# A change to a kernel

A Trainium2 kernel in raw Bass. Each change is traced through the code before it is run; then its result is given, and at the end why.

## The inputs

From the reference program:

~~~python
D_MODEL = 1024
BATCH = 1
SEQ = 512
DEPTH = 2
A_HEADS = 4
A_DK = 128
A_DV = 128
A_KD = A_HEADS * A_DK
A_WIDTH = A_HEADS * A_DV
A_CHUNK = 64
B_Q_HEADS = 8
B_KV_HEADS = 2
B_HEAD_DIM = 64
B_WIDTH = B_Q_HEADS * B_HEAD_DIM
B_KV_WIDTH = B_KV_HEADS * B_HEAD_DIM
WINDOW = 128
ROPE_DIM = B_HEAD_DIM // 4
ROPE_THETA = 500000.0
AB_IN_WIDTH = 2 * A_KD + 2 * A_WIDTH + B_WIDTH + 2 * B_KV_WIDTH
AB_OUT_WIDTH = A_WIDTH + B_WIDTH
POOL_WINDOWS = (2, 4, 8, 16)
POOL_GROUPS = 4
POOL_GROUP = D_MODEL // POOL_GROUPS
D_FF = 2816
CONV_WIDTH = 3
N_EVEN = (DEPTH + 1) // 2
N_ODD = DEPTH // 2
ALPHA = (2.0 * DEPTH) ** 0.25
BETA = (8.0 * DEPTH) ** -0.25
LN_EPS = 1e-5
RMS_EPS = 1e-6
F32 = jnp.float32
GRID_W = 64
CTX_LEN = 256
N_EVEN_2 = (DEPTH + 1) // 2
N_ODD_2 = DEPTH // 2
EPS = 1e-6
RWKV_HEAD = 64
RWKV_HEADS = (3 * D_MODEL // 4) // RWKV_HEAD
RWKV_W = RWKV_HEADS * RWKV_HEAD
LORA_W = 64
LORA_A = 64
FOUR_GROUPS = 4
FOUR_W = D_MODEL - RWKV_W
MIX_W = RWKV_W + FOUR_W
def setup_inputs(seed=0):
    out = dict(first_inputs(seed))
    for name, value in second_inputs(seed + 1).items():
        if name != "x":
            out[name + "_2"] = value
    return out
def setup_inputs(seed=0):
    import zlib
    import numpy as np
    out = dict(_drawn_inputs(seed))
    spreads = {}
    factors = {'hgrn_norm_g': 8.0,
     'attn_sinks': 8.0,
     'pool_scale': 8.0,
     'ffn_conv_b': 7.052,
     'ev_w2_2': 5.269,
     'ev_lnx_b_2': 4.407}
    for name, (base, spread) in spreads.items():
        noise = np.random.default_rng([zlib.crc32(name.encode()), seed]).standard_normal(out[name].shape)
        drawn = base * np.exp(spread * noise) if base else spread * noise
        out[name] = __import__('jax').numpy.asarray(drawn.astype(out[name].dtype))
    for name, factor in factors.items():
        out[name] = (out[name] * factor).astype(out[name].dtype)
    return out
~~~

## The kernel

This version passes the check below. Parts that the changes do not touch are left out, as marked.

~~~python
from contextlib import ExitStack
import math
import numpy as np
import concourse.bass as bass
from concourse import mybir
F32 = mybir.dt.float32
I32 = mybir.dt.int32
ALU = mybir.AluOpType
ACT = mybir.ActivationFunctionType
AX = mybir.AxisListType
P = 128
D = 1024
DT = D // P
T = 512
TC = 256
TA = T + TC
# ... lines 17 to 22 left out
AH = 4
BH, BD = 8, 64
RT = 6
# ... lines 26 to 30 left out
CH = 128
LEVELS = 7
# ... lines 33 to 37 left out
    ("norm_pre", 16), ("norm_post", 16),
    ("mu", 20), ("rw", 9 * RT),
    ("decay", 16),
]
CONSTS = [("ident", P), ("ones", P), ("eps", 5)]
FIRST_CONSTS = [
# ... lines 44 to 50 stand in the diff
    ("ax_cos", T), ("ax_sin", T), ("swap64", P), ("incl_up", P), ("strict_low", P),
]
DFT = [("c512", 4 * T), ("s512", 4 * T), ("c256", 2 * TC), ("s256", 2 * TC), ("f64", 2 * P)]
def offsets(items):
    at, out = 0, {}
# ... lines 56 to 65 left out
def constants():
    p = np.arange(P)
    t = {}
    t["ident"] = np.eye(P)
# ... lines 70 to 72 left out
    for m in range(P):
        if m % 64 < 8:
            perm[m + 8, m] = 1
        elif m % 64 < 16:
# ... lines 77 to 82 left out
    t["type4"] = (p[:, None] % 4 == np.arange(4)[None])
    t["type2"] = (p[:, None] % 2 == np.arange(2)[None])
# ... lines 85 to 87 left out
        same = p[:, None] // n == p[None] // n
        low[:, m] = same & (p[:, None] % n >= n // 2) & (p[None] % n < n // 2)
    t["up"] = low.transpose(2, 1, 0).reshape(P, -1)
    k = np.arange(256)
    rel = p[:, None] + 128 - k[None]
    t["band"] = np.where((rel >= 0) & (rel < 128), 0.0, -1e30)
    w = np.array(POOL_WINDOWS)[:, None]
    t["pool_fix"] = np.broadcast_to((w / np.minimum(np.arange(16)[None] + 1, w)).reshape(1, -1), (P, 64))
# ... lines 96 to 102 stand in the diff
    c0, c1, cr = (np.concatenate([np.asarray(t[n], np.float32) for n, _ in group], 1) for group in (CONSTS, FIRST_CONSTS, RW_CONSTS))
    q = {"swap64": t["swap64"], "incl_up": p[:, None] <= p[None], "strict_low": p[:, None] > p[None]}
    q["dist_f"] = np.maximum(p[None] - p[:, None], 0)
    q["dist_b"] = np.maximum(p[:, None] - p[None], 0)
    q["pos1"] = np.broadcast_to(p[None] + 1, (P, P))
    q["pos1r"] = np.broadcast_to(P - p[None], (P, P))
# ... lines 109 to 113 left out
    q["ax_cos"] = np.concatenate([np.cos(ang), np.cos(ang)])
    q["ax_sin"] = np.concatenate([-np.sin(ang), np.sin(ang)])
    c2 = np.concatenate([np.asarray(q[n], np.float32) for n, _ in CONSTS2], 1)
# ... lines 117 to 127 left out
PE, DVE, ACTE, POOL = "pe_done", "dve_done", "act_done", "pool_done"
# ... lines 129 to 140 left out
        self.ps = ctx.enter_context(nc.psum_tensor("ps", [P, 8, 512], F32))
# ... lines 142 to 144 left out
    def says(self, key, *event):
        self.count[key] += 1
        self.mark(key, *event)
        return self.sems[key], 1
# ... lines 149 to 152 left out
    def mark(self, key, *event):
        if event:
            assert event not in self.events, event
            self.events[event] = (key, self.count[key])
    def when(self, *event):
        key, value = self.known.get(event, (PE, 1))
        assert value > 0, event
        return self.sems[key], value
    def now(self, key):
        return self.sems[key], self.count[key]
    def at(self, name, shape, place=None):
# ... lines 164 to 177 left out
        at, size = P_AT[name]
        return self.par[:, at + a:at + a + (size - a if n is None else n)]
    def c(self, name, a=0, n=None):
        at, size = C_AT[name]
        return self.cst[:, at + a:at + a + (size - a if n is None else n)]
    def f(self, name, a=0, n=None):
        at, size = C1_AT[name]
        return self.cst1[:, at + a:at + a + (size - a if n is None else n)]
    def r(self, name, a=0, n=None):
        at, size = R_AT[name]
        return self.rwc[:, at + a:at + a + (size - a if n is None else n)]
# ... lines 189 to 196 left out
def flat_ps(k, bank, n):
    return flat(k.ps[:, bank:bank + 2, :])[:, 0:n]
# ... lines 199 to 363 left out
def rows_dve(k, st, name, gate, sq, between, bank=lambda n: n % 4):
    v, R, XA = k.nc.vector, k.R, k.XA
    for n in range(DT):
# ... lines 367 to 370 left out
        if n == 3:
            v.wait_ge(*k.now(DVE))
            v.tensor_tensor(sq[:, 0:2, :], R[:, 0:2, :], R[:, 2:4, :], ALU.add).then_inc(*k.says(DVE, st, "half"))
        if n == 4:
            v.wait_ge(*k.when(st, "half sum"))
# ... lines 376 to 382 left out
        if n == 6:
# ... lines 384 to 386 left out
            v.tensor_tensor(sq[:, 0:2, :], sq[:, 0:2, :], sq[:, 4:6, :], ALU.add).then_inc(*k.says(DVE, st, "squares added"))
# ... lines 388 to 399 left out
def rows_hook(k, st, name, sq, kt):
    pe, ones = k.nc.tensor, k.c("ones")
    def hook(n, b, kk):
        if n == 5 and kk == 0:
            pe.wait_ge(*k.when(st, "half"))
            for j in range(2):
                mm = pe.matmul(k.ps[:, C_BANK, :], ones, sq[:, j, :], start=(j == 0), stop=(j == 1))
            mm.then_inc(*k.says(PE, st, "half sum"))
        if n == DT - 1 and kk == 3 * kt // 4:
# ... lines 409 to 412 left out
            pe.wait_ge(*k.when(st, "squares added"))
# ... lines 414 to 480 left out
    bank, s = PRODUCT_AT[j]
    return k.ps[:, 4 * (n % 2) + bank, s * HALF:(s + 1) * HALF]
def left_sums_dve(k, l, n):
    v, A, S = k.nc.vector, left_blocks(k, l, n), k.LS[n % 2]
# ... lines 485 to 489 left out
    v.tensor_tensor(S[:, 2, :, :], A[0, 0], A[1, 0], ALU.subtract).then_inc(*k.says(DVE))
    settled(k, v.tensor_tensor(S[:, 0, :, :], A[1, 0], A[1, 1], ALU.add))
    settled(k, v.tensor_tensor(S[:, 1, :, :], S[:, 0, :, :], A[0, 0], ALU.subtract))
    v.tensor_tensor(S[:, 3, :, :], A[0, 1], S[:, 1, :, :], ALU.subtract).then_inc(*k.says(DVE, "left sums", l, n))
# ... lines 494 to 502 left out
def ffn_pe(k, l):
# ... lines 504 to 506 left out
    for n in range(FT):
        g = k.slab(f"w_up{l}", n)
        A, S, R = left_blocks(k, l, n), k.LS[n % 2], k.RS4
# ... lines 510 to 556 left out
def ffn_act(k, l):
# ... lines 558 to 561 left out
    for n in range(FT):
# ... lines 563 to 565 left out
        a.copy(k.P1[:, n % 2, :], product(k, n, 1)).then_inc(*k.says(ACTE, "first product", l, n))
# ... lines 567 to 607 left out
    sums = rows_hook(k, st, name, k.down_sq, FT)
# ... lines 609 to 637 left out
NCH = T // CH
# ... lines 639 to 647 left out
        mm = pe.matmul(k.ps[:, bank, :], wv[:, kk, (i % 2) * P:(i % 2 + 1) * P], k.H[:, kk, 0:T], start=(kk == 0), stop=(kk == DT - 1))
# ... lines 649 to 651 left out
def ab_tile_act(k, tile, bank):
    a = k.nc.scalar
    a.wait_ge(*k.when("ab mm", tile))
    a.copy(k.Z[:, Z_OF[tile], :], k.ps[:, bank, :]).then_inc(*k.says(ACTE, "ab kept", tile))
def window_values_pe(k, bank):
# ... lines 657 to 661 left out
    mm.then_inc(*k.says(PE, "window values mm"))
    k.mark(PE, "slab used", g)
def window_values_act(k, bank):
    a = k.nc.scalar
    a.wait_ge(*k.when("window values mm"))
    a.copy(k.VB[:].rearrange("p t n -> p (t n)"), k.ps[:, bank, :]).then_inc(*k.says(ACTE, "window values"))
# ... lines 668 to 674 left out
        mm = pe.matmul(k.ps[:, 4 + t, 0:256], k.H[:, kk, t * P:(t + 1) * P], wv[:, kk, :], start=(kk == 0), stop=(kk == DT - 1))
# ... lines 676 to 691 left out
    raw, lb, one = k.p("lb_raw"), k.lbs[:, 0, :], k.lbs[:, 1, :]
# ... lines 693 to 753 left out
def level_gaps_dve(k, m):
    v, E = k.nc.vector, k.E[m % 2]
    half = 1 << m
# ... lines 757 to 769 left out
def level_kept_dve(k, m):
    v = k.nc.vector
    v.wait_ge(*k.when("level mm", m))
    scores = k.ps[:, 0:AH, :].rearrange("p h (c t) -> p (h c) t", t=CH)
    out = k.ATT[:].rearrange("p h (c t) -> p (h c) t", t=CH)
    mask = (k.f("up", m * P, P) if m < LEVELS else k.c("ident")).unsqueeze(1).broadcast_to([P, AH * NCH, CH])
# ... lines 776 to 826 left out
        rows, bank = slice(64 * r, 64 * r + 64), 4 + 2 * r
# ... lines 828 to 831 left out
def block_turn_pe(k, b):
    pe, e0 = k.nc.tensor, key_start(b) // P
    S = k.SM[b % 2]
# ... lines 835 to 840 left out
        bank = 4 + 2 * r
# ... lines 842 to 849 left out
        rows, bank = slice(64 * r, 64 * r + 64), 4 + 2 * r
# ... lines 851 to 856 left out
def block_maximum_dve(k, b):
    v, ks = k.nc.vector, key_start(b)
    w = 256 - ks
    S = k.SM[b % 2]
# ... lines 861 to 879 left out
    S, st = k.SM[b % 2], k.stats[:, b % 2, :, :]
# ... lines 881 to 893 left out
        v.tensor_scalar(k.DG[:, g, :], k.c("ident"), den[:, g:g + 1], None, ALU.mult).then_inc(*k.says(DVE))
# ... lines 895 to 898 left out
        bank = 4 + 2 * r
# ... lines 900 to 906 left out
        rows, bank = slice(64 * r, 64 * r + 64), 4 + 2 * r
        a.wait_ge(*k.when("attention mm", b, r))
        at = T + (b % 2) * P
# ... lines 910 to 979 left out
        mm = pe.matmul(o, k.VA[:, c, h * P:(h + 1) * P], k.ATT[:, h, c * CH:(c + 1) * CH], start=True, stop=(c == 0))
# ... lines 981 to 985 left out
    at = slice(c * CH, (c + 1) * CH)
# ... lines 987 to 1017 left out
        v.tensor_tensor(k.H[:, h, 0:T], k.E[1][:, h, :], k.B[:, h, :], ALU.mult).then_inc(*k.says(DVE, "mixed", h))
def mixer1_pe(k):
    pe = k.nc.tensor
    for j, bank in enumerate((0, 1, 4, 5)):
# ... lines 1022 to 1166 left out
def ab_out_pe(k):
    pe, st = k.nc.tensor, ("norm", 0, 0)
    sums = rows_hook(k, st, "ab_out", k.sq, DT)
# ... lines 1170 to 1182 left out
    for s in range(2):
        for kk in range(4):
            if s == 0:
                pe.wait_ge(*k.when("mixed", kk))
# ... lines 1187 to 1278 left out
    mm = pe.matmul(k.ps[:, MEAN_BANK, :], ones, k.R[:, r, :], start=(n == 0), stop=(n == DT - 1))
# ... lines 1280 to 1282 left out
    mm = pe.matmul(k.ps[:, SQUARE_BANK, :], ones, k.pool_sq[:, r, :], start=(n == 0), stop=(n == DT - 1))
# ... lines 1284 to 1365 left out
    mm = pe.matmul(k.ps[:, PRE_BANK, :], k.c("ones"), (k.sq, k.sq2)[layer][:, kk, :], start=(kk == 0), stop=(kk == DT - 1))
# ... lines 1367 to 1404 left out
def out_rstd_act(k, st, parts, bank=OUT_BANK):
# ... lines 1406 to 1427 left out
        mm = k.nc.tensor.matmul(k.ps[:, 2 * (n % 2) + b, 0:tn], wv[:, kk, (n % 2) * P:(n % 2 + 1) * P], k.O[:, kk, t0:t0 + tn],
                                start=(start and kk == depth[0]), stop=(stop and kk == depth[-1]))
    return mm
def last_head_pe(k):
# ... lines 1432 to 1436 left out
    pe.wait_ge(*k.when("out added", p))
# ... lines 1438 to 1443 left out
def even_out_pe(k):
    pe, st, ones = k.nc.tensor, EVEN_POST, k.c("ones")
    pe.wait_ge(*k.when("head done", RT - 1))
    for n in range(DT):
# ... lines 1448 to 1450 left out
        for b in range(2):
            if n < 2:
                mm = even_out_part_pe(k, n, b, (RT - 1,), False, True)
            elif n == DT - 1 and b == 1:
                even_out_part_pe(k, n, b, range(5), True, False)
                pe.wait_ge(*k.when(st, "squares added", 5))
# ... lines 1457 to 1547 left out
CK = 64
NK = TA // CK
NU = 2 * NK
SLOTS = 32
# ... lines 1552 to 1562 left out
def half(h):
    return slice(64 * h, 64 * h + 64)
# ... lines 1565 to 1570 left out
def mix_dve(k, out, pc, pl, s, *event):
# ... lines 1572 to 1582 left out
    more(ol[:, :-GRID_W], pl[:, GRID_W:], 4).then_inc(*k.says(DVE, "mixed", *event))
# ... lines 1584 to 1597 left out
        mm = k.nc.tensor.matmul(k.ps[:, bank + n, 0:tn], lhsT, rhs[:, t0:t0 + tn], start=True, stop=True)
# ... lines 1599 to 1648 left out
def walk_ready_dve(k):
# ... lines 1650 to 1652 left out
    for b in range(2):
        v.tensor_copy(k.TT[:, :, 32 * b:32 * b + 1], k.r("ident64")[:, 32 * b:32 * b + 1].unsqueeze(1).broadcast_to([P, NU, 1])).then_inc(*k.says(DVE))
    v.memset(k.ZH[:], 0.0).then_inc(*k.says(DVE, "rwkv ready"))
def even_in_act(k):
    a = k.nc.scalar
    for j in range(2):
        a.wait_ge(*k.when("tile", f"FOUR{j}"))
        a.copy(k.FOUR[:, j, 0:TC], k.ps[:, 4 + 2 * j, 0:TC]).then_inc(*k.says(ACTE))
        a.copy(k.FOUR[:, j, TC:TA], k.ps[:, 5 + 2 * j, :]).then_inc(*k.says(ACTE, "four", j))
    a.wait_ge(*k.when("mixed", "WL"))
# ... lines 1663 to 1674 left out
    at, n = F_AT[name]
# ... lines 1676 to 1706 left out
def channel_dft_act(k):
    a = k.nc.scalar
    for t in range(TA // P):
        a.wait_ge(*k.when("channel dft", t))
        a.copy(k.PQ[:, t, :, :], k.ps[:, t % 2, :].rearrange("p (a n) -> p a n", a=2)).then_inc(*k.says(ACTE, "channel dft kept", t))
def time_dft_act(k):
    act = k.nc.scalar
    for a in range(2):
        for b, (c, s, t0, tn, u0) in enumerate(FPARTS):
            act.wait_ge(*k.when("time dft", a, b))
            act.copy(k.O[:, RT + a, t0:t0 + tn], k.ps[:, b, 0:tn]).then_inc(*k.says(ACTE, "fourier", a, b))
def lora_bank(q, what, d):
    if q == 0:
        return {"decay": (0, 6), "rate": (2, 0)}[what][d]
    return {"decay": (2, 4), "rate": (6, 0)}[what][d]
def lora_free_pe(k, q, what, d):
    pe = k.nc.tensor
    if q == 0:
# ... lines 1725 to 1731 stand in the diff
        pe.wait_ge(*k.when("bonus", q - 1))
    elif q > 1:
        pe.wait_ge(*k.when("head centred", q - 2))
def lora_pe(k, q):
    k.nc.tensor.wait_ge(*k.when("w2a2", q))
    for j, (what, src) in enumerate((("decay", k.WL), ("rate", k.AL))):
        for d in range(2):
            lora_free_pe(k, q, what, d)
            wide_mm(k, lora_bank(q, what, d), k.ws[half(d), j, :], src[half(d), :], what + " mm", q, d)
def lora_act(k, q):
    a = k.nc.scalar
    for what, to_of, name, w in (("decay", k.LW, "decay sigmoid", 0), ("rate", k.A, "rate", 2)):
        for d in range(2):
            a.wait_ge(*k.when(what + " mm", q, d))
            if q:
                a.wait_ge(*k.when("end of operands", q - 1))
                a.wait_ge(*k.when("by token mm", q - 1, 5))
            for to, at in TOKENS[d]:
                ins = a.activation(to_of[:, d, to], flat_ps(k, lora_bank(q, what, d), TA)[:, at], ACT.Sigmoid, bias=rw(k, q, w + d))
# ... lines 1751 to 1777 left out
    key_squares_pe(k, q)
    pe.wait_ge(*k.when("rate", q, 0))
    tile_pe(k, f"v{q}", 6)
def last_tiles_pe(k):
    pe = k.nc.tensor
# ... lines 1783 to 1789 stand in the diff
    F, LW, AR, G = k.F[:, d, :], k.LW[:, d, :], k.AR[q % 2][:, d, :, :, :], k.GS[:, d, :]
    v.wait_ge(*k.when("decay sigmoid", q, d))
    if q:
        v.wait_ge(*k.when("by token mm", q - 1, 5))
    settled(k, v.tensor_tensor_scan(F, k.r("scan64"), LW, 0.0, ALU.mult, ALU.add))
    mid, end = by_chunk(F)[:, :, 31:32], by_chunk(F)[:, :, CK - 1:CK]
    v.tensor_tensor(G.unsqueeze(2), end, mid, ALU.subtract).then_inc(*k.says(DVE))
    settled(k, v.tensor_tensor(AR[:, :, 1, :], by_chunk(F), mid.broadcast_to([P, NK, CK]), ALU.subtract))
    v.tensor_tensor(G[:, 0:NK - 1].unsqueeze(2), G[:, 0:NK - 1].unsqueeze(2), mid[:, 1:NK, :], ALU.add).then_inc(*k.says(DVE))
    v.tensor_tensor(AR[:, :, 0, :], AR[:, :, 1, :], by_chunk(LW), ALU.subtract).then_inc(*k.says(DVE, "decay sums", q, d))
def decays_act(k, q, d):
    a, AR = k.nc.scalar, k.AR[q % 2][:, d, :, :, :]
    a.wait_ge(*k.when("decay sums", q, d))
    a.activation(k.EC[:, q % 2, d, :], k.GS[:, d, :], ACT.Exp, scale=-DECAY).then_inc(*k.says(ACTE))
    a.activation(by_chunk(k.LW[:, d, :]), AR[:, :, 1, :], ACT.Exp, scale=DECAY).then_inc(*k.says(ACTE))
    a.activation(AR[:, :, 0, :], AR[:, :, 0, :], ACT.Exp, scale=-DECAY).then_inc(*k.says(ACTE))
    settled_act(k, a.activation(AR[:, :, 1, :], AR[:, :, 1, :], ACT.Exp, scale=-DECAY), "decays", q, d)
def mix_keys_dve(k, q):
# ... lines 1808 to 1811 left out
    v.tensor_scalar(k.KK[:], k.SRC[1], rw(k, q, 4), None, ALU.mult).then_inc(*k.says(DVE, "keys scaled", q))
# ... lines 1813 to 1818 left out
def key_squares_pe(k, q):
    pe = k.nc.tensor
    pe.wait_ge(*k.when("key square", q))
    pe.wait_ge(*k.when("mixed", "k", q))
    wide_mm(k, 2, k.r("blk64"), k.KS, "key squares mm", q)
def key_square_act(k, q):
    a = k.nc.scalar
    a.wait_ge(*k.when("keys scaled", q))
# ... lines 1827 to 1829 left out
def key_floor_act(k, q):
    a = k.nc.scalar
    a.wait_ge(*k.when("key squares mm", q))
    a.activation(k.KS[:], flat_ps(k, 2, TA), ACT.Relu, bias=k.c("eps", 3, 1)).then_inc(*k.says(ACTE, "key squares", q))
# ... lines 1834 to 1838 left out
def both_norms_act(k, q):
# ... lines 1840 to 1842 left out
    a.activation(k.SQ[:], flat_ps(k, 0, TA), ACT.Ln, bias=k.c("eps", 2, 1), scale=1.0 / 64).then_inc(*k.says(ACTE, "head variance read", p))
# ... lines 1844 to 1847 left out
def operands_dve(k, q):
    v = k.nc.vector
    KK, KS, r, k0 = k.KK, k.KS, k.SRC[0], k.SRC[1]
    for d in range(2):
        F, A = k.F[:, d, :], k.A[:, d, :]
        v.wait_ge(*k.when("rate", q, d))
        v.wait_ge(*k.when("decays", q, d))
        settled(k, v.tensor_scalar(F, A, rw(k, q, 5), k.KA1[:, q:q + 1], ALU.mult, ALU.add))
        for to, at in TOKENS[d]:
            v.tensor_tensor(F[:, to], F[:, to], k0[:, at], ALU.mult).then_inc(*k.says(DVE))
    v.wait_ge(*k.when("key norm", q))
    settled(k, v.tensor_tensor(KK[:], KK[:], KS[:], ALU.mult))
    for to, at in TOKENS[1]:
        v.tensor_tensor(KS[:, at], k.F[:, 0, at], k.F[:, 1, to], ALU.add).then_inc(*k.says(DVE))
    v.wait_ge(*k.now(DVE))
    for d in range(2):
        F, A, LW, AR = k.F[:, d, :], k.A[:, d, :], k.LW[:, d, :], k.AR[q % 2][:, d, :, :, :]
        for to, at in TOKENS[d]:
            v.scalar_tensor_tensor(A[:, to], A[:, to], -1.0, KK[:, at], ALU.mult, ALU.mult).then_inc(*k.says(DVE))
        v.tensor_tensor(F, F, LW, ALU.mult).then_inc(*k.says(DVE))
        v.wait_ge(*k.now(DVE))
        v.tensor_tensor(A, A, LW, ALU.mult).then_inc(*k.says(DVE))
        for to, at in TOKENS[d]:
            cs = slice(to.start // CK, to.stop // CK)
            v.tensor_tensor(AR[:, cs, 0, :], AR[:, cs, 0, :], by_chunk(KK[:, at]), ALU.mult).then_inc(*k.says(DVE))
            v.tensor_tensor(AR[:, cs, 1, :], AR[:, cs, 1, :], by_chunk(r[:, at]), ALU.mult).then_inc(*k.says(DVE))
        k.mark(DVE, "operands", q, d)
# ... lines 1875 to 1962 stand in the diff
            q = quarter(h, b)
            a.copy(lanes[q, u0:u1, :], k.SC[q, u0:u1, 0, 32 * b + 1:32 * b + 32]).then_inc(*k.says(ACTE, "gathered", p, n, h, b))
    k.mark(ACTE, "gathered", p, n)
def inverse_turn_dve(k, p):
    v = k.nc.vector
# ... lines 1968 to 1970 left out
def inverse_head_dve(k, p):
# ... lines 1972 to 1974 left out
    for i in range(1, 16):
        tmp = k.tmp[:, 0:2 * i * i].rearrange("p (b c j) -> p b c j", b=2, c=i)
        row = N2[:, :, 32 * i:33 * i].unsqueeze(2).broadcast_to([P, 2, i, i])
        settled(k, v.tensor_tensor(tmp, row, square[:, :, 0:i, 0:i], ALU.mult))
        settled(k, v.tensor_reduce(square[:, :, 0:i, i], tmp, AX.X, ALU.add))
def inverse_tail_dve(k, p):
# ... lines 1981 to 1984 left out
        row = k.XN[:, 32 * i:33 * i].unsqueeze(1).broadcast_to([P, 16, i])
        settled(k, v.tensor_tensor(tmp, row, below[:, 0:16, 0:i], ALU.mult))
        settled(k, v.tensor_reduce(below[:, 0:16, i], tmp, AX.X, ALU.add))
    v.transpose(k.GT[:].rearrange("p (i s) -> p i s", s=SLOTS), k.XT[:, 0:1024].rearrange("p (c i) -> p i c", i=32)[:, 1:32, :])\
        .then_inc(*k.says(DVE, "inverse turned", p))
    for h in range(2):
        q = quarter(h, 0)
        v.transpose(k.TC[q, :], k.XT[q, 0:1024]).then_inc(*k.says(DVE, "inverse back", p, h))
def spread_act(k, p):
# ... lines 1994 to 1996 left out
    a.wait_ge(*k.when("inverse turned", p))
    lanes = k.GT[:].rearrange("p (t s) -> p s t", s=SLOTS)
    for h in range(2):
        for b in range(2):
            q = quarter(h, b)
            a.copy(k.TT[q, :, 32 * b + 1:32 * b + 32], lanes[q, 0:NU, :]).then_inc(*k.says(ACTE, "spread", p, h, b))
    k.mark(ACTE, "spread", p)
def combine_pe(k, p):
    pe = k.nc.tensor
    back = k.TC[:].rearrange("p (c s) -> p c s", s=SLOTS)
    pe.wait_ge(*k.when("inverse back", p, 1))
    pe.wait_ge(*(k.when("head variance read", p - 1) if p else k.when("four gate", 1)))
    for u in range(NU):
        for h in range(2):
            mm = pe.matmul(k.ps[half(h), u // 16, (u % 16) * 32:(u % 16 + 1) * 32], k.SC[half(h), u, 0, :], back[half(h), :, u], start=True, stop=True)
        if u == 15:
            mm.then_inc(*k.says(PE, "half product", p, 0))
    mm.then_inc(*k.says(PE, "half product", p, 1))
    pe.wait_ge(*k.when("spread", p))
    pe.wait_ge(*(k.when("key squares", p + 1) if p + 1 < RT else k.when("head gate", p)))
    for u in range(NU):
        if u % 15 == 0:
            pe.wait_ge(*k.when("half product kept", p, u // 15))
        for h in range(2):
            mm = pe.matmul(k.ps[half(h), 2 + u // 16, (u % 16) * 32:(u % 16 + 1) * 32],
                           k.ZH[half(h), 32 * u:32 * u + 64], k.TT[half(h), u, 32:64], start=True, stop=True)
# ... lines 2023 to 2025 left out
def combine_act(k, p):
    a = k.nc.scalar
    for n, (u0, un) in enumerate(((0, 16), (16, 8))):
        a.wait_ge(*k.when("half product", p, n))
        for h in range(2):
            q = quarter(h, 1)
            ins = a.copy(k.ZH[q, 32 * u0:32 * (u0 + un)], k.ps[q, n, 0:32 * un])
            ins.then_inc(*k.says(ACTE, "half product kept", p, n, h))
        k.mark(ACTE, "half product kept", p, n)
    for n, (u0, un) in enumerate(((0, 16), (16, 8))):
        a.wait_ge(*k.when("corner", p, n))
        for h in range(2):
            q = quarter(h, 0)
            ins = a.copy(k.TT[q, u0:u0 + un, 32:64], k.ps[q, 2 + n, 0:32 * un].rearrange("p (u t) -> p u t", t=32))
            ins.then_inc(*k.says(ACTE, "corner kept", p, n, h))
        k.mark(ACTE, "corner kept", p, n)
# ... lines 2042 to 2109 stand in the diff
def walk_act(k, p):
    a = k.nc.scalar
    for c in range(NK):
        for d in range(2):
            a.wait_ge(*k.when("rhs", p, d, c))
            a.copy(k.PB[:, d, :], k.ps[:, chain_bank(d, c, "rhs"), 0:CK]).then_inc(*k.says(ACTE, "rhs kept", p, d, c))
        for d in range(2):
            a.wait_ge(*k.when("solved", p, d, c))
            a.copy(k.SC[:, NK * d + c, 0, :], k.ps[:, chain_bank(d, c, "solved"), 2 * CK:3 * CK]).then_inc(*k.says(ACTE, "solved kept", p, d, c))
        for d in range(2):
            if c + 1 < NK:
                a.wait_ge(*k.when("state mm", p, d, c + 1))
                a.mul(k.SC[:, NK * d + c, 2, :], k.ps[:, chain_bank(d, c, "state"), CK:2 * CK], k.EC[:, p % 2, d, c:c + 1])\
                    .then_inc(*k.says(ACTE, "state", p, d, c + 1))
def out_added_dve(k, p):
    v, O = k.nc.vector, k.O[:, p, :]
    v.wait_ge(*k.when("chunk out", p, 0, NK - 1))
    settled(k, v.tensor_tensor(O, O, flat_ps(k, 4, TA), ALU.add))
    v.wait_ge(*k.when("chunk out", p, 1, NK - 1))
    for to, at in TOKENS[1]:
        ins = v.tensor_tensor(O[:, at], O[:, at], flat_ps(k, 6, TA)[:, to], ALU.add)
        ins.then_inc(*k.says(DVE, "out added", p, to.start))
    k.mark(DVE, "out added", p)
def head_mean_pe(k, p):
# ... lines 2134 to 2140 stand in the diff
    v.wait_ge(*k.when("head mean", p))
    v.scalar_tensor_tensor(O, flat_ps(k, 4 if p == RT - 1 else 0, TA), -1.0 / 64, O, ALU.mult, ALU.add).then_inc(*k.says(DVE, "head centred", p))
def head_square_act(k, p):
    a = k.nc.scalar
    a.wait_ge(*k.when("head centred", p))
    a.wait_ge(*(k.when("head done", p - 1) if p else k.when("fourier gated", 1)))
    a.activation(k.SQ[:], k.O[:, p, :], ACT.Square).then_inc(*k.says(ACTE, "head squares", p))
def head_gate_act(k, p):
    a, bank, to = k.nc.scalar, 2 if p == RT - 1 else 0, gate_home(k, p)
# ... lines 2150 to 2152 left out
    else:
        a.wait_ge(*k.when("end of operands", p))
# ... lines 2155 to 2311 left out
def axial_dve(k, what, X, t0, j):
# ... lines 2313 to 2318 left out
    v.tensor_tensor(x, x, rot, ALU.add).then_inc(*k.says(DVE, *what, "turned", j))
# ... lines 2320 to 2388 left out
        mm = pe.matmul(k.ps[:, 3 + 4 * (u % 2), 0:256], k.H[:, kk, t * P:(t + 1) * P], wv[:, kk, :], start=(kk == 0), stop=(kk == DT - 1))
# ... lines 2390 to 2392 left out
def value_unit_act(k, u):
    a, s, t = k.nc.scalar, u // NC, u % NC
    a.wait_ge(*k.when("value unit", u))
    a.copy(k.V[:, t, s * 256:(s + 1) * 256], k.ps[:, 3 + 4 * (u % 2), 0:256]).then_inc(*k.says(ACTE, "value kept", u))
def c2(k, name, a=0, n=None):
    at, size = C2_AT[name]
# ... lines 2399 to 2433 left out
        b.bank = 4 * n
# ... lines 2435 to 2444 left out
def retention_scores_pe(k, h):
# ... lines 2446 to 2449 left out
    pe.wait_ge(*k.when("od", "k", "turned", RH - 1))
    for c in range(NC):
        mm = pe.transpose(k.ps[:, b.bank + c // 4, (c % 4) * P:(c % 4 + 1) * P], k.Kr[:, h, c * P:(c + 1) * P], k.c("ident"))
    mm.then_inc(*k.says(PE, "keys turned", h))
    for c in range(NL):
        mm = pe.matmul(k.ps[:, b.bank + 2, c * P:(c + 1) * P], k.Kr[:, h, TC + c * P:TC + (c + 1) * P], k.Q[:, h, c * P:(c + 1) * P], start=True, stop=True)
    mm.then_inc(*k.says(PE, "retention scores", h))
def retention_scores_dve(k, h):
    v, b = k.nc.vector, k.heads[h % 2]
    ps = flat_ps(k, b.bank, TA).rearrange("p (c t) -> p c t", t=P)
    if h == 1:
        v.wait_ge(*k.when("latents out", 1))
    v.wait_ge(*k.when("keys turned", h))
# ... lines 2463 to 2468 left out
    v.wait_ge(*k.when("retention scores", h))
    v.tensor_tensor(b.ATT[:], k.ps[:, b.bank + 2, :].rearrange("p (c t) -> p c t", c=NL), k.DD[:, h, :].unsqueeze(1).broadcast_to([P, NL, P]), ALU.mult).then_inc(*k.says(DVE))
    for d in range(2):
        v.tensor_tensor(b.QX[:, d, :].rearrange("p (c t) -> p c t", t=CH), k.Q[:, h, :].rearrange("p (c t) -> p c t", t=CH),
                        k.XI[:, d, h, :].unsqueeze(1).broadcast_to([P, NL, P]), ALU.mult).then_inc(*k.says(DVE))
def retention_states_pe(k, h):
    pe, b = k.nc.tensor, k.heads[h % 2]
    pe.wait_ge(*k.when("keys decayed", h))
# ... lines 2477 to 2500 left out
        mm = pe.matmul(o, b.R[:, 1, NL - 1 - c, :], b.QX[:, 1, a], start=False, stop=True)
# ... lines 2502 to 2578 left out
def odd_out_pe(k):
# ... lines 2580 to 2594 left out
    for n in range(3, DT):
# ... lines 2596 to 2599 left out
        for kk in range(DT):
            if n == DT - 1 and kk == 5:
                pe.wait_ge(*k.when(st, "squares added", 5))
# ... lines 2603 to 2610 left out
def lay_memory(k):
# ... lines 2612 to 2622 left out
    k.VT = k.at("V64", [P, 2, NK, CK], ring + NSLOT * SLOT2)
# ... lines 2624 to 2643 left out
    k.S = k.at("S", [P, NCH - 1, AH, P])
# ... lines 2645 to 2665 left out
    k.AR = [k.at("AR0", [P, 2, NK, 2, CK]), k.at("AR1", [P, 2, NK, 2, CK], xa)]
# ... lines 2667 to 2677 left out
    k.LW, k.A = k.at("LW", [P, 2, TA]), k.at("A", [P, 2, TA])
    k.F, k.KK, k.KS = k.at("F", [P, 2, TA]), k.at("KK", [P, TA]), k.at("KS", [P, TA])
    keys, lanes = k.at("keys", [P, TA]), k.top
    rv = k.at("queries_values", [P, 2, TA])
    k.SRC = [rv[:, 0, :], keys[:], rv[:, 1, :]]
# ... lines 2683 to 2685 left out
    k.SC = k.at("SC", [P, NU, 4, CK])
    k.TOK = k.at("TOK", [P, NU, 2, CK])
# ... lines 2688 to 2696 left out
    k.Kr, values = k.at("Kr", [P, RH, TA]), k.top
# ... lines 2698 to 2830 left out
def slabs(w, cols, tiles=2):
# ... lines 2832 to 2905 left out
~~~

## The check

Each version is built for the chip and then run in the instruction-level simulator with its race detector on. The run must end, and the outputs must be finite and agree with the reference within bounds. A version can fail by a data race, a semaphore race, a deadlock, NaN or inf, wrong values, a read of memory that it has not written, or a refusal by the build. The simulator fills memory that was never written with NaN and refuses most reads of bytes that still belong to an earlier tile.

## Change 1, to the kernel above

~~~diff
--- before.py
+++ after.py
@@ -44,7 +44,7 @@
     ("rope_perm", P), ("inv_freq", 1), ("rope_sign", 1), ("up", LEVELS * P), ("band", 256), ("pool_fix", 4 * 16), ("scan_reset", T),
 ]
 RW_CONSTS = [
-    ("blk64", P), ("type4", 4), ("type2", 2), ("scan64", TA), ("mask256", 256), ("ident64", 64), ("flip64", 64),
+    ("blk64", P), ("type4", 4), ("type2", 2), ("scan64", TA), ("mask128", 128), ("ident64", 64), ("flip64", 64),
 ]
 CONSTS2 = [
     ("dist_f", P), ("dist_b", P), ("pos1", P), ("pos1r", P), ("zpos", 2),
@@ -96,7 +96,7 @@
     t["scan_reset"] = np.broadcast_to((np.arange(T) % CH != 0)[None], (P, T))
     t["scan64"] = np.broadcast_to((np.arange(TA) % 64 != 0)[None], (P, TA))
     s, t64 = p[:, None] % 64, np.arange(64)[None]
-    t["mask256"] = np.concatenate([s < t64, s <= t64, s < t64, s <= t64], 1)
+    t["mask128"] = np.concatenate([s < t64, s <= t64], 1)
     t["ident64"] = s == t64
     t["flip64"] = s == 63 - t64
     t["eps"] = np.broadcast_to(np.array([[LN_EPS, EPS, GN_EPS, -1e-24, 1e-24]]), (P, 5))
@@ -1725,7 +1725,7 @@
         pe.wait_ge(*{("decay", 0): k.when("tanh"), ("decay", 1): k.when("four", 1),
                      ("rate", 0): k.when("mixed", "AL"), ("rate", 1): k.when("decay sigmoid", 0, 0)}[what, d])
     elif (what, d) == ("decay", 0):
-        pe.wait_ge(*k.when("masked", q - 1, 1, 5))
+        pe.wait_ge(*k.when("masked", q - 1, 1, 2))
     elif (what, d) == ("decay", 1):
         pe.wait_ge(*k.when("by token", q - 1, 5))
     elif (what, d) == ("rate", 0):
@@ -1783,7 +1783,7 @@
     pe.wait_ge(*k.when("head centred", RT - 2))
     tile_pe(k, f"g{RT - 2}", 0)
     head_variance_pe(k, RT - 2)
-    pe.wait_ge(*k.when("masked", RT - 1, 1, 5))
+    pe.wait_ge(*k.when("masked", RT - 1, 1, 2))
     tile_pe(k, f"g{RT - 1}", 2)
 def decay_sums_dve(k, q, d):
     v = k.nc.vector
@@ -1875,88 +1875,118 @@
     k.mark(DVE, "end of operands", q)
 def bonus_products_dve(k, q):
     k.nc.vector.scalar_tensor_tensor(k.KS[:], k.SRC[0], rw(k, q, 6), k.KS[:], ALU.mult, ALU.mult).then_inc(*k.says(DVE, "bonus products", q))
+def scores_group_pe(k, q, d, i):
+    pe, n = k.nc.tensor, 3 * d + i
+    if n >= 2:
+        pe.wait_ge(*k.when("masked", q, (n - 2) // 3, (n - 2) % 3))
+    for j in range(4):
+        c = 4 * i + j
+        at = slice(c * CK, (c + 1) * CK)
+        for bank, keys, side in ((2 * (n % 2), k.A, 0), (2 * (n % 2) + 1, k.F, 1)):
+            for h in range(2):
+                rhs = k.AR[q % 2][half(h), d, c, :, :].rearrange("p a t -> p (a t)")
+                mm = pe.matmul(k.ps[half(h ^ side), bank, j * 128:(j + 1) * 128], keys[half(h), d, at], rhs, start=True, stop=True)
+    mm.then_inc(*k.says(PE, "scores", q, d, i))
+def token_pe(k, u, a):
+    pe, ident = k.nc.tensor, k.r("ident64")
+    d, c = divmod(u, NK)
+    at = slice(c * CK, (c + 1) * CK)
+    for h in range(2):
+        if a:
+            mm = pe.matmul(k.ps[half(h), 5, (u % 8) * CK:(u % 8 + 1) * CK], k.A[half(h), d, at], ident[half(h), :], start=True, stop=True)
+        else:
+            mm = pe.matmul(k.ps[half(1 - h), 4, (u % 8) * CK:(u % 8 + 1) * CK], k.F[half(h), d, at], ident[half(h), :], start=True, stop=True)
+    return mm
+def value_turned_pe(k, c):
+    for h in range(2):
+        mm = k.nc.tensor.matmul(k.ps[half(1 - h), 6 + c // 8, (c % 8) * CK:(c % 8 + 1) * CK], k.SRC[2][half(h), c * CK:(c + 1) * CK],
+                                k.r("ident64")[half(h), :], start=True, stop=True)
+    return mm
+def value_flipped_pe(k, c):
+    other = 3 - c if c < 4 else 15 - c
+    for h in range(2):
+        mm = k.nc.tensor.matmul(k.ps[half(h), 6 + c // 8, (c % 8) * CK:(c % 8 + 1) * CK], k.r("flip64")[half(h), :], k.VT[half(h), 0, other, :],
+                                start=True, stop=True)
+    return mm
 def scores_pe(k, q):
-    pe, ident = k.nc.tensor, k.r("ident64")
-    val = k.SRC[2]
+    pe = k.nc.tensor
     if q == 0:
         pe.wait_ge(*k.when("fourier", 1, 1))
         pe.wait_ge(*k.when("key squares", 0))
-    for d in range(2):
-        pe.wait_ge(*k.when("operands", q, d))
-        for i in range(NK // 2):
-            n = 6 * d + i
-            if n >= 4:
-                pe.wait_ge(*k.when("masked", q, (n - 4) // 6, (n - 4) % 6))
-            for j in range(2):
-                c = 2 * i + j
-                at = slice(c * CK, (c + 1) * CK)
-                for h in range(2):
-                    rhs = k.AR[q % 2][half(h), d, c, :, :].rearrange("p a t -> p (a t)")
-                    pe.matmul(k.ps[half(h), n % 4, j * 256:j * 256 + 128], k.A[half(h), d, at], rhs, start=True, stop=True)
-                for h in range(2):
-                    rhs = k.AR[q % 2][half(h), d, c, :, :].rearrange("p a t -> p (a t)")
-                    mm = pe.matmul(k.ps[half(h), n % 4, j * 256 + 128:j * 256 + 256], k.F[half(h), d, at], rhs, start=True, stop=True)
-            mm.then_inc(*k.says(PE, "scores", q, d, i))
-        if d == 1:
+    pe.wait_ge(*k.when("operands", q, 0))
+    scores_group_pe(k, q, 0, 0)
+    scores_group_pe(k, q, 0, 1)
+    pe.wait_ge(*(k.when("out added", q - 1) if q else k.when("mixed", "v", q)))
+    for c in range(NK):
+        turned = value_turned_pe(k, c)
+        if c < 8:
+            mm = token_pe(k, c, 1)
+        if c == 7:
+            mm.then_inc(*k.says(PE, "by token mm", q, 0))
+    turned.then_inc(*k.says(PE, "values turned", q))
+    scores_group_pe(k, q, 0, 2)
+    pe.wait_ge(*k.when("values", q))
+    for c in range(NK):
+        flipped = value_flipped_pe(k, c)
+        if c < 8:
+            mm = token_pe(k, c, 0)
+        if c == 7:
+            mm.then_inc(*k.says(PE, "by token mm", q, 1))
+    flipped.then_inc(*k.says(PE, "values flipped", q))
+    pe.wait_ge(*k.when("operands", q, 1))
+    scores_group_pe(k, q, 1, 0)
+    scores_group_pe(k, q, 1, 1)
+    for g in range(1, 3):
+        pe.wait_ge(*k.when("by token", q, 2 * g - 1))
+        for u in range(8 * g, 8 * g + 8):
+            kept = token_pe(k, u, 1)
+            mm = token_pe(k, u, 0)
+        kept.then_inc(*k.says(PE, "by token mm", q, 2 * g))
+        mm.then_inc(*k.says(PE, "by token mm", q, 2 * g + 1))
+        if g == 1:
+            scores_group_pe(k, q, 1, 2)
             pe.wait_ge(*k.when("values back", q))
             pe.wait_ge(*k.when("bonus products", q))
             wide_mm(k, 6, k.r("blk64"), k.KS, "bonus mm", q)
-        if d == 0:
-            pe.wait_ge(*(k.when("out added", q - 1) if q else k.when("mixed", "v", q)))
-            for c in range(NK):
-                for h in range(2):
-                    mm = pe.matmul(k.ps[half(h), 6 + c // 8, (c % 8) * CK:(c % 8 + 1) * CK], val[half(h), c * CK:(c + 1) * CK], ident[half(h), :], start=True, stop=True)
-            mm.then_inc(*k.says(PE, "values turned", q))
-        for g in range(3 * d, 3 * d + 3):
-            if g >= 2:
-                pe.wait_ge(*k.when("by token", q, g - 2))
-            for j in range(4):
-                c = (4 * g + j) % NK
-                at = slice(c * CK, (c + 1) * CK)
-                for h in range(2):
-                    pe.matmul(k.ps[half(h), 4 + g % 2, j * 128:j * 128 + 64], k.F[half(h), d, at], ident[half(h), :], start=True, stop=True)
-                for h in range(2):
-                    mm = pe.matmul(k.ps[half(h), 4 + g % 2, j * 128 + 64:j * 128 + 128], k.A[half(h), d, at], ident[half(h), :], start=True, stop=True)
-            mm.then_inc(*k.says(PE, "by token mm", q, g))
-        if d == 0:
-            pe.wait_ge(*k.when("values", q))
-            for c in range(NK):
-                other = 3 - c if c < 4 else 15 - c
-                for h in range(2):
-                    mm = pe.matmul(k.ps[half(h), 6 + c // 8, (c % 8) * CK:(c % 8 + 1) * CK], k.r("flip64")[half(h), :], k.VT[half(h), 0, other, :], start=True, stop=True)
-            mm.then_inc(*k.says(PE, "values flipped", q))
 def masks_dve(k, q, d):
     v = k.nc.vector
-    mask = k.r("mask256").rearrange("p (a t) -> p a t", a=4).unsqueeze(1).broadcast_to([P, 2, 4, CK])
-    for i in range(NK // 2):
-        n, u = 6 * d + i, NK * d + 2 * i
+    mask = k.r("mask128").rearrange("p (a t) -> p a t", a=2).unsqueeze(1).broadcast_to([P, 4, 2, CK])
+    for i in range(3):
+        n, u = 3 * d + i, NK * d + 4 * i
         v.wait_ge(*k.when("scores", q, d, i))
-        v.tensor_tensor(k.SC[:, u:u + 2, :, :], k.ps[:, n % 4, :].rearrange("p (u a t) -> p u a t", u=2, a=4), mask, ALU.mult)\
+        v.tensor_tensor(k.SC[:, u:u + 4, 0:2, :], k.ps[:, 2 * (n % 2), :].rearrange("p (u a t) -> p u a t", u=4, a=2), mask, ALU.mult)\
+            .then_inc(*k.says(DVE, "masked keys", q, d, i))
+        v.tensor_tensor(k.SC[:, u:u + 4, 2:4, :], k.ps[:, 2 * (n % 2) + 1, :].rearrange("p (u a t) -> p u a t", u=4, a=2), mask, ALU.mult)\
             .then_inc(*k.says(DVE, "masked", q, d, i))
 def bonus_dve(k, q):
     v = k.nc.vector
     v.wait_ge(*k.when("bonus mm", q))
     v.tensor_tensor(k.O[:, q, :], flat_ps(k, 6, TA), k.SRC[2], ALU.mult).then_inc(*k.says(DVE, "bonus", q))
-GATHERS = ((0, 5, 0, 12), (1, 3, 12, 20), (1, 5, 20, 24))
+GATHERS = ((0, 2, 0, 12), (1, 1, 12, 20), (1, 2, 20, 24))
+def token_act(k, q, g):
+    a, u = k.nc.scalar, 8 * (g // 2)
+    a.wait_ge(*k.when("by token mm", q, g))
+    a.copy(k.TOK[:, u:u + 8, 1 - g % 2, :], k.ps[:, 5 - g % 2, :].rearrange("p (u i) -> p u i", u=8)).then_inc(*k.says(ACTE, "by token", q, g))
 def scores_act(k, q):
     a = k.nc.scalar
     a.wait_ge(*k.when("values turned", q))
     a.copy(k.VT[:, 0, :, :].rearrange("p c i -> p (c i)"), flat_ps(k, 6, TA)).then_inc(*k.says(ACTE, "values", q))
-    for g in range(6):
-        a.wait_ge(*k.when("by token mm", q, g))
-        a.copy(k.TOK[:, 4 * g:4 * g + 4, :, :].rearrange("p u a i -> p (u a i)"), k.ps[:, 4 + g % 2, :]).then_inc(*k.says(ACTE, "by token", q, g))
-        if g == 2:
-            a.wait_ge(*k.when("values flipped", q))
-            a.copy(k.VT[:, 1, :, :].rearrange("p c i -> p (c i)"), flat_ps(k, 6, TA)).then_inc(*k.says(ACTE, "values back", q))
-            gather_act(k, q, 0)
-        elif g == 4:
-            gather_act(k, q, 1)
+    token_act(k, q, 0)
+    token_act(k, q, 1)
+    a.wait_ge(*k.when("values flipped", q))
+    a.copy(k.VT[:, 1, :, :].rearrange("p c i -> p (c i)"), flat_ps(k, 6, TA)).then_inc(*k.says(ACTE, "values back", q))
+    gather_act(k, q, 0)
+    token_act(k, q, 2)
+    token_act(k, q, 3)
+    gather_act(k, q, 1)
+    token_act(k, q, 4)
+    token_act(k, q, 5)
     gather_act(k, q, 2)
 def gather_act(k, p, n):
     a, (d, i, u0, u1) = k.nc.scalar, GATHERS[n]
     if p == 0 and n == 0:
         a.wait_ge(*k.when("lanes cleared"))
-    a.wait_ge(*k.when("masked", p, d, i))
+    a.wait_ge(*k.when("masked keys", p, d, i))
     lanes = k.GT[:].rearrange("p (t s) -> p s t", s=SLOTS)
     for h in range(2):
         for b in range(2):
@@ -2042,68 +2072,96 @@
 def chain_bank(d, c, what):
     x = c % 2
     return 2 * d + {"rhs": x, "solved": 1 - x, "state": x}[what]
+def chunk_ps(k, h, d, c):
+    return k.ps[half(h), 4 + 2 * d + c // 8, (c % 8) * CK:(c % 8 + 1) * CK]
+def out_values_pe(k, p, d, c):
+    if c:
+        k.nc.tensor.wait_ge(*k.when("chunk out", p, d, c - 1))
+    for h in range(2):
+        mm = k.nc.tensor.matmul(chunk_ps(k, h, d, c), k.VT[half(1 - h), d, c, :], k.SC[half(1 - h), NK * d + c, 3, :], start=True, stop=False)
+    mm.then_inc(*k.says(PE, "out values", p, d, c))
 def out_pe(k, p, d, c):
     pe, u = k.nc.tensor, NK * d + c
-    for h in range(2):
-        o = k.ps[half(h), 4 + 2 * d + c // 8, (c % 8) * CK:(c % 8 + 1) * CK]
-        pe.matmul(o, k.VT[half(h), d, c, :], k.SC[half(h), u, 3, :], start=True, stop=False)
+    pe.wait_ge(*k.when("out values", p, d, c))
     if c:
         for h in range(2):
-            o = k.ps[half(h), 4 + 2 * d + c // 8, (c % 8) * CK:(c % 8 + 1) * CK]
-            pe.matmul(o, k.SC[half(h), u - 1, 2, :], k.AR[p % 2][half(h), d, c, 1, :], start=False, stop=False)
+            pe.matmul(chunk_ps(k, h, d, c), k.SC[half(h), u - 1, 2, :], k.AR[p % 2][half(h), d, c, 1, :], start=False, stop=False)
     for h in range(2):
-        o = k.ps[half(h), 4 + 2 * d + c // 8, (c % 8) * CK:(c % 8 + 1) * CK]
-        mm = pe.matmul(o, k.SC[half(h), u, 0, :], k.SC[half(h), u, 1, :], start=False, stop=True)
+        mm = pe.matmul(chunk_ps(k, h, d, c), k.SC[half(h), u, 0, :], k.SC[half(h), u, 1, :], start=False, stop=True)
     mm.then_inc(*k.says(PE, "chunk out", p, d, c))
-def walk_inputs_pe(k, p, d, c):
-    pe, ident = k.nc.tensor, k.r("ident64")
+def rhs_values_pe(k, p, d, c):
     for h in range(2):
-        pe.matmul(k.ps[half(h), chain_bank(d, c, "state"), CK:2 * CK], k.TOK[half(h), NK * d + c, 0, :], k.VT[half(h), d, c, :], start=True, stop=False)
-    if c:
-        for h in range(2):
-            pe.matmul(k.ps[half(h), chain_bank(d, c, "state"), CK:2 * CK], ident[half(h), :], k.SC[half(h), NK * d + c - 1, 2, :], start=False, stop=False)
+        mm = k.nc.tensor.matmul(k.ps[half(h), chain_bank(d, c, "rhs"), 0:CK], k.SC[half(1 - h), NK * d + c, 2, :], k.VT[half(1 - h), d, c, :],
+                                start=True, stop=(c == 0))
+    mm.then_inc(*k.says(PE, "rhs values", p, d, c))
+    if c == 0:
+        k.mark(PE, "rhs", p, d, 0)
+def state_values_pe(k, p, d, c):
+    for h in range(2):
+        mm = k.nc.tensor.matmul(k.ps[half(h), chain_bank(d, c, "state"), CK:2 * CK], k.TOK[half(1 - h), NK * d + c, 0, :], k.VT[half(1 - h), d, c, :],
+                                start=True, stop=False)
+    mm.then_inc(*k.says(PE, "state values", p, d, c))
+def state_kept_pe(k, p, d, c):
+    k.nc.tensor.wait_ge(*k.when("state values", p, d, c))
+    for h in range(2):
+        k.nc.tensor.matmul(k.ps[half(h), chain_bank(d, c, "state"), CK:2 * CK], k.r("ident64")[half(h), :], k.SC[half(h), NK * d + c - 1, 2, :],
+                           start=False, stop=False)
 def walk_pe(k, p):
     pe = k.nc.tensor
     pe.wait_ge(*k.when("corner kept", p, 1))
     pe.wait_ge(*k.when("values back", p))
     pe.wait_ge(*k.when("by token", p, 5))
     for d in range(2):
-        for h in range(2):
-            mm = pe.matmul(k.ps[half(h), chain_bank(d, 0, "rhs"), 0:CK], k.SC[half(h), NK * d, 2, :], k.VT[half(h), d, 0, :], start=True, stop=True)
-        mm.then_inc(*k.says(PE, "rhs", p, d, 0))
+        rhs_values_pe(k, p, d, 0)
     for c in range(NK):
         if c:
             for d in range(2):
+                pe.wait_ge(*k.when("rhs values", p, d, c))
                 pe.wait_ge(*k.when("state", p, d, c))
                 for h in range(2):
                     mm = pe.matmul(k.ps[half(h), chain_bank(d, c, "rhs"), 0:CK], k.AR[p % 2][half(h), d, c, 0, :], k.SC[half(h), NK * d + c - 1, 2, :],
                                    start=False, stop=True)
                 mm.then_inc(*k.says(PE, "rhs", p, d, c))
-            if c == 1 and p + 1 < RT:
+        if c == 1:
+            if p + 1 < RT:
                 pe.wait_ge(*k.when("mixed", "r", p + 1))
+            out_values_pe(k, p, 0, 0)
+        elif c:
             out_pe(k, p, 0, c - 1)
         for d in range(2):
             pe.wait_ge(*k.when("rhs kept", p, d, c))
             for h in range(2):
                 mm = pe.matmul(k.ps[half(h), chain_bank(d, c, "solved"), 2 * CK:3 * CK], k.TT[half(h), NK * d + c, :], k.PB[half(h), d, :], start=True, stop=True)
             mm.then_inc(*k.says(PE, "solved", p, d, c))
+        if c == 1:
+            out_pe(k, p, 0, 0)
         if c + 1 < NK:
             for d in range(2):
-                walk_inputs_pe(k, p, d, c)
+                state_values_pe(k, p, d, c)
+        if c:
+            out_values_pe(k, p, 0, c)
+        if c == 1:
+            if p + 1 < RT:
+                pe.wait_ge(*k.when("mixed", "v", p + 1))
+            out_values_pe(k, p, 1, 0)
+        if c + 1 < NK:
             for d in range(2):
+                if c:
+                    state_kept_pe(k, p, d, c)
+            for d in range(2):
+                pe.wait_ge(*k.when("state values", p, d, c))
                 pe.wait_ge(*k.when("solved kept", p, d, c))
                 for h in range(2):
                     mm = pe.matmul(k.ps[half(h), chain_bank(d, c, "state"), CK:2 * CK], k.TOK[half(h), NK * d + c, 1, :], k.SC[half(h), NK * d + c, 0, :],
                                    start=False, stop=True)
                 mm.then_inc(*k.says(PE, "state mm", p, d, c + 1))
         if c:
-            if c == 1 and p + 1 < RT:
-                pe.wait_ge(*k.when("mixed", "v", p + 1))
             out_pe(k, p, 1, c - 1)
         if c + 1 < NK:
             for d in range(2):
-                for h in range(2):
-                    pe.matmul(k.ps[half(h), chain_bank(d, c + 1, "rhs"), 0:CK], k.SC[half(h), NK * d + c + 1, 2, :], k.VT[half(h), d, c + 1, :], start=True, stop=False)
+                rhs_values_pe(k, p, d, c + 1)
+        if c:
+            out_values_pe(k, p, 1, c)
     for d in range(2):
         pe.wait_ge(*k.when("solved kept", p, d, NK - 1))
         out_pe(k, p, d, NK - 1)
@@ -2134,7 +2192,7 @@
     pe = k.nc.tensor
     pe.wait_ge(*k.when("out added", p))
     if p + 1 < RT:
-        pe.wait_ge(*k.when("masked", p + 1, 1, 5))
+        pe.wait_ge(*k.when("masked", p + 1, 1, 2))
     wide_mm(k, 0, k.r("blk64"), k.O[:, p, :], "head mean", p)
 def head_centred_dve(k, p):
     v, O = k.nc.vector, k.O[:, p, :]
~~~

### Trace

1. Hunks in order.
- `mask256` becomes `mask128` (128 columns of `rwc`, two blocks).
- `lora_free_pe`, `last_tiles_pe`, `head_mean_pe`: `("masked", .., 1, 5)` becomes `(.., 1, 2)`.
- `scores_pe`: six groups of four chunks; A products go to bank 2*(n%2), F products to the next bank in the opposite 64 partitions. A tokens use bank 5, F tokens bank 4 (opposite half). Values use banks 6/7, turned into the opposite half.
- `masks_dve`: two writes a group into `SC` slots 0:2 and 2:4, with new event "masked keys". `GATHERS` is renumbered; `token_act` and `scores_act` are new orders.
- Walk: separate `out_values_pe`, `rhs_values_pe`, `state_values_pe`, each with its own PE event, and `state_kept_pe`, which waits for "state values".

2. Shapes. A bank of 512 holds `u=4, a=2, t=64`, and j*128 runs 0..384. `mask128` viewed as [P,2,64] broadcasts to [P,4,2,64], equal to `SC[:, u:u+4, 0:2, :]`. The old mask repeated the pair (s<t, s<=t), so both slot pairs get the same mask as before. u is 12d+4i: 0,4,8,12,16,20, which covers 24. `rwc` shrinks by 512 bytes a partition. Each mask op has one PSUM input. Closed.

3. Do the swapped halves stay consistent? F scores: row h goes to `half(h ^ 1)`, so slots 2,3 hold head h in half 1-h. Token F (slot 0 of `TOK`, since 1-g%2 = 0 for odd g, bank 5-1 = 4) goes to half 1-h. Token A (even g, slot 1, bank 5) stays in half h. Values are turned to half 1-h; the flip keeps the half, so `VT[:,1]` is also swapped. Readers:
- `rhs_values_pe`: `SC[half(1 - h), .., 2]` with `VT[half(1 - h)]`, out half h.
- `state_values_pe`: `TOK[half(1 - h), .., 0]` with the same `VT` half.
- `out_values_pe`: slot 3 with the same `VT` half.
- State, solved and slot 1 operands remain at half h.

Operands share their partitions in each matmul, with row and column starts at 0 or 64, as the Trainium skill requires for tile positions. All heads match.

4. Does a row-tile change hit one bank and quadrant in flight? The Trainium skill's PSUM page says TensorE writes from different row tiles into one bank × quadrant collide. The swap makes values matmuls (row 1-h) share an output with row-h matmuls, so each switch needs a wait.
- rhs: row 1-h values, then `pe.wait_ge(*k.when("rhs values", p, d, c))`, then row h.
- state at c=0: `state_mm` waits "state values" itself. At c≥1 `state_kept_pe` waits first.
- out: `out_pe` waits "out values"; the next `out_values_pe` waits "chunk out" c-1.
- `rhs_values_pe(c+1)` writes bank 2d+1-x, last written by solved(c), row h; "solved kept" for both d was waited above it.
- `state_values_pe(c)` writes bank 2d+x, last written by rhs(c); "rhs kept" was waited for both d.
- solved(c) in bank 2d+1-x follows the state from c-1, whose "state" event was waited before rhs(c).

All switches are covered.

5. Same test in `scores_pe`. Banks 0 and 2 always map row h to half h; banks 1 and 3 always map row h to half 1-h, so groups agree. Bank 1 and 3 after a walk: the last writer is rhs(11) (x=1), row h, completed through "rhs kept". Banks 0 and 2 end with solved(11), waited as "solved kept". Turned (row h, half 1-h) to flipped (row h, half h) in banks 6/7: "values" lies between. Flipped to the full-row bonus matmul: "values back" lies between. Tokens in bank 4 after walk outputs: "out added" lies between. Lora in banks 2/3, 4/5 and 6/7 waits masked, by token 5 and bonus. Closed.

6. Accumulation bits. `start=True` clears a bank's quadrants. In banks 4..7 only one chunk group is open per bank and quadrant, since `out_values_pe(c)` waits chunk c-1. In banks 0..3, rhs(c) is finished and read before the state(c) start clears the bank; rhs(c+1) opens in the other bank after solved(c) was read. No open partial sum is cleared.

7. Walk trips. c=0: rhs comes from values alone, with `k.mark(PE, "rhs", p, d, 0)` on the same count; solved, state values, state mm, rhs values 1. c=1: out values (0,0), solved, out (0,0), state values, out values (0,1), wait "mixed v", out values (1,0), state, out (1,0), rhs values 2, out values (1,1). c=6: out (0,5), then out values (0,6), out (1,5), out values (1,6). c=11: out (.,10), out values (.,11); the tail does out (.,11). Every PE self-wait names an event issued earlier. The "mixed r" wait still precedes bank 4 and "mixed v" precedes bank 6. "mixed v" now precedes the state mm of c=1. The previous order already blocked every later walk step there; only a waiter on state 2 could form a cycle, and `walk_act` is the printed one.

8. PSUM hazards against readers. Group n≥2 waits masked n-2: n=2 waits (0,0), n=3 (0,1), n=4 (0,2), n=5 (1,0). "masked" is the second write, after both banks of the pair were read. The last "masked" (1,2) therefore frees all four banks for the three renamed waits. Tokens of g=1 wait by token 1, g=2 by token 3; each is the later of the pair, so both banks are free.

9. Does a gather that waits only "masked keys" leave slots 2,3 unordered for the walk? `gather_act` reads only slot 0, covered by `u0:u1` = 0:12 after (0,2), 12:20 after (1,1), 20:24 after (1,2). The walk reads slots 2,3 later. `combine_pe` waits "inverse back", a higher count of the same DVE semaphore, produced from the gathered lanes after the masks; the count includes "masked" (1,2). Ordered.

10. Overwriting of operands: `lora_act` and `decay_sums_dve` wait "by token mm" q-1, 5, which is now the last PE instruction of `scores_pe`, after all score groups and the bonus. In the g loop `kept` precedes `mm` in program order and its increment is counted first, so the counts match execution. In the first loop "by token mm" 0 is taken at c=7 and "values turned" at c=11, also in order.

11. Deadlock. ACT: values, tokens 0,1, values back, gather 0, tokens 2,3, gather 1, tokens 4,5, gather 2. PE issues score (0,2) before "values", and (1,1) before tokens 2,3, so gather 0 and gather 1 are reachable. (1,2) waits masked (1,0), whose score is issued. Does PE's "out added" wait stand before score (0,2), where it formerly stood after all d=0 groups? Yes. If DVE ran `masks_dve(q, 0)` before `out_added_dve(q - 1)`, mask (0,2) would wait for a score that PE issues only after "out added". The DVE call order is left out, so this stays unsettled; the printed lines show no cycle.

12. Forecast. The riskiest new access is the row-tile switch within one accumulated bank and quadrant, closed by the "rhs values", "state values", "out values" and "chunk out" waits. The halves agree at every reader and the renumbered events cover their banks. What remains is the unseen DVE order of step 11. The forecast is a pass.

Verdict before the run: it passes the check (chance of passing: 83 in 100).

### Result

The version passed the check.

## Why change 1 passed

A near version failed with a data race:

~~~text
PsumBankConflict: PSUM bank conflict (core 0): PE WRITE(ps) and the earlier PE WRITE(ps) both use PSUM bank 4, partitions 0-31, and nothing orders them: the earlier instruction is PE instruction #2901 and engine PE is only synchronized with PE instructions through #2896. PSUM collision: two Tensor Engine matmuls from different row tiles (stationary operands at SBUF partitions 0 and 64, tiling mode 64x64) write the same PSUM bank quadrant (partitions 0-63 and 0-63) without ordering. The PE array runs different row tiles of one tiling mode concurrently; on trn2 this is NRT error 1004 (PSUM_COLLISION) at 4 or more fp32 columns per matmul and silently wrong sums at 1-2 columns.
[cut]
~~~

From that version to this one:

~~~diff
--- before.py
+++ after.py
@@ -2076,4 +2076,6 @@
     return k.ps[half(h), 4 + 2 * d + c // 8, (c % 8) * CK:(c % 8 + 1) * CK]
 def out_values_pe(k, p, d, c):
+    if c:
+        k.nc.tensor.wait_ge(*k.when("chunk out", p, d, c - 1))
     for h in range(2):
         mm = k.nc.tensor.matmul(chunk_ps(k, h, d, c), k.VT[half(1 - h), d, c, :], k.SC[half(1 - h), NK * d + c, 3, :], start=True, stop=False)
~~~

The change turns values, F tokens and F scores into the opposite 64 partitions, so `out_values_pe` multiplies from `half(1 - h)` into `chunk_ps` half h, while `out_pe` multiplies from `half(h)` into the same half. Both write bank `4 + 2 * d + c // 8`, so consecutive matmuls come from different row tiles. The PSUM skill page states the rule: two TensorE writes from different row tiles of one tiling mode into one bank × quadrant must be synchronised, since the array may run them together.

The place most easily broken is `out_values_pe(k, p, d, c)` following `out_pe(k, p, d, c - 1)`. The line that keeps it right is `k.nc.tensor.wait_ge(*k.when("chunk out", p, d, c - 1))`; the reverse switch is held by `("out values", p, d, c)` in `out_pe`.

The near version lacks only that wait. Its message names bank 4, operands at partitions 0 and 64, an earlier PE instruction #2901, and synchronisation only through #2896. Bank 4 is d=0 with c below 8, so the pair is likely the `out_pe` of one chunk and the `out_values_pe` of the next. The message does not name the functions. The older kernel kept rows and columns at `half(h)` for every term, so one quadrant saw one row tile.

On a chip. No chip run of this version is shown, and a pass in the simulator leaves that open.

The trace in hindsight. The forecast was right. Step 4 decided it: it named the row-tile rule and cited "the next `out_values_pe` waits "chunk out" c-1", the very line the near version lacks. Step 10 is right in "which is now the last PE instruction of `scores_pe`, after all score groups and the bonus": for g=2 `kept` and `mm` carry by token 4 and 5, with 5 last, and the bonus is issued in g=1, so that count does hold. Step 11 rested on the left-out DVE call order; the pass settles that no deadlock arises from it in the simulator. Step 7's "mixed v" doubt is settled likewise.

To carry over. When a change makes accumulating matmuls read operands from the other partition half, check that every switch of row tile of one tiling mode within one PSUM bank and quadrant has a completion wait or an explicit drain, in both directions.
